# A change to a kernel

A Trainium2 kernel in Tile. Each change is traced through the code before it is run; then its result is given, and at the end why.

## The inputs

From the reference program:

~~~python
D_MODEL = 2048
BATCH = 1
SEQ = 512
DEPTH = 1
DEC_BATCH = 1
DEC_SEQ = 32
PAST_LEN = 128
CHUNK = 64
MEM_LEN = 256
RET_HEADS = 8
RET_HEAD_DIM = 128
RET_WIDTH = RET_HEADS * RET_HEAD_DIM
GMLP_GROUPS = 4
GMLP_GROUP_DIM = 128
GMLP_WIDTH = GMLP_GROUPS * GMLP_GROUP_DIM
GMLP_CHUNK = 128
XA_HEADS = 4
XA_HEAD_DIM = 128
XA_WIDTH = XA_HEADS * XA_HEAD_DIM
MIX_WIDTH = RET_WIDTH + GMLP_WIDTH + XA_WIDTH
IN_WIDTH = 4 * RET_WIDTH + 3 * GMLP_WIDTH + 2 * XA_WIDTH
ROPE_BASE = 10000.0
EPS = 1e-6
kernel_name = "hybrid_retention_gmlp_memxattn_stream_step"
_first_inputs = setup_inputs
_narrow_inputs = setup_inputs
_drawn_inputs = setup_inputs
def setup_inputs(seed: int = 0) -> dict:
    key = jax.random.key(seed)
    ks = jax.random.split(key, 20)
    f32 = jnp.float32
    nrm = lambda k, shape, scale: jax.random.normal(k, shape, f32) * scale
    return {
        "x_prompt": nrm(ks[0], (BATCH, SEQ, D_MODEL), 1.0),
        "x_sample": nrm(ks[1], (DEC_BATCH, DEC_SEQ, D_MODEL), 1.0),
        "mem_prompt": nrm(ks[2], (BATCH, MEM_LEN, D_MODEL), 1.0),
        "state_ret": nrm(ks[3], (DEPTH, DEC_BATCH, RET_HEADS, RET_HEAD_DIM, RET_HEAD_DIM), 0.5),
        "cache_mem_k": nrm(ks[4], (DEPTH, DEC_BATCH, MEM_LEN, XA_HEADS, XA_HEAD_DIM), 1.0),
        "cache_mem_v": nrm(ks[5], (DEPTH, DEC_BATCH, MEM_LEN, XA_HEADS, XA_HEAD_DIM), 1.0),
        "g_norm": 1.0 + nrm(ks[6], (DEPTH, D_MODEL), 0.02),
        "w_in": nrm(ks[7], (DEPTH, D_MODEL, IN_WIDTH), D_MODEL ** -0.5),
        "g_ret": 1.0 + nrm(ks[8], (DEPTH, RET_WIDTH), 0.02),
        "g_gmlp": 1.0 + nrm(ks[9], (DEPTH, GMLP_WIDTH), 0.02),
        "w_s": nrm(ks[10], (DEPTH, GMLP_GROUPS, GMLP_CHUNK, GMLP_CHUNK), GMLP_CHUNK ** -0.5),
        "b_s": 1.0 + nrm(ks[11], (DEPTH, GMLP_GROUPS, GMLP_CHUNK), 0.02),
        "g_mem": 1.0 + nrm(ks[12], (DEPTH, D_MODEL), 0.02),
        "w_mem_kv": nrm(ks[13], (DEPTH, D_MODEL, 2 * XA_WIDTH), D_MODEL ** -0.5),
        "w_out": nrm(ks[14], (DEPTH, MIX_WIDTH, D_MODEL), MIX_WIDTH ** -0.5),
        "g_final": 1.0 + nrm(ks[15], (D_MODEL,), 0.02),
    }
def setup_inputs(seed=0):
    import zlib
    import numpy as np
    out = dict(_first_inputs(seed))
    spreads = {}
    factors = {}
    for name, (base, spread) in spreads.items():
        noise = np.random.default_rng([zlib.crc32(name.encode()), seed]).standard_normal(out[name].shape)
        drawn = base * np.exp(spread * noise) if base else spread * noise
        out[name] = __import__('jax').numpy.asarray(drawn.astype(out[name].dtype))
    for name, factor in factors.items():
        out[name] = (out[name] * factor).astype(out[name].dtype)
    return out
def setup_inputs(seed=0):
    out = dict(_narrow_inputs(seed))
    wider = {'g_ret': 9.13, 'g_gmlp': 3.22, 'b_s': 11.68, 'g_mem': 3.26, 'g_final': 3.09}
    for name, times in wider.items():
        mean = out[name].mean()
        out[name] = (mean + times * (out[name] - mean)).astype(out[name].dtype)
    return out
def setup_inputs(seed=0):
    import zlib
    import numpy as np
    out = dict(_drawn_inputs(seed))
    spreads = {}
    factors = {}
    for name, (base, spread) in spreads.items():
        noise = np.random.default_rng([zlib.crc32(name.encode()), seed]).standard_normal(out[name].shape)
        drawn = base * np.exp(spread * noise) if base else spread * noise
        out[name] = __import__('jax').numpy.asarray(drawn.astype(out[name].dtype))
    for name, factor in factors.items():
        out[name] = (out[name] * factor).astype(out[name].dtype)
    return out
~~~

## The kernel

This version passes the check below. Parts that the changes do not touch are left out, as marked.

~~~python
from contextlib import ExitStack
from itertools import chain, zip_longest
import concourse.bass as bass
import concourse.tile as tile
from concourse import mybir
from concourse._compat import with_exitstack
F32 = mybir.dt.float32
F32R = mybir.dt.float32r
AF = mybir.ActivationFunctionType
ALU = mybir.AluOpType
AX = mybir.AxisListType
P = 128
D = 2048
KT = 16
TP = 512
TS = 32
T = TP + TS
TH = T // 2
RH = 8
GG = 4
XH = 4
MEM = 256
EPS = 1e-6
DH = 128
KS = 8
# ... lines 26 to 28 left out
PAIRS = ([(f"xa{h}", C_AQ + h * P, C_AG + h * P) for h in range(XH)]
# ... lines 30 to 32 left out
NO = 8
CAT = (["xa0", "xa1", "xa2", "xa3", "r4", "r5", "g0", "g2"] + ["r0", "r1", "r2", "r3", "r6", "r7", "g1", "g3"])
ORDER = [n for n, _, _ in PAIRS] + [f"o{i}" for i in range(NO)]
K_ID, K_TRI, K_KA, K_KD, K_KS, K_QD, K_QD2, K_COS, K_SIN, K_ALL = (
    0, 128, 256, 264, 272, 280, 288, 296, 840, 1384)
G_MEM, G_NORM, G_RET, G_FIN, G_ALL = 0, KT, 2 * KT, 2 * KT + RH, 3 * KT + RH
def constant_table():
# ... lines 40 to 48 left out
    t[:64, K_COS:K_COS + T] = np.cos(ang)
    t[64:, K_COS:K_COS + T] = np.cos(ang)
    t[:64, K_SIN:K_SIN + T] = -np.sin(ang)
    t[64:, K_SIN:K_SIN + T] = np.sin(ang)
    g = np.array(GAMMA, np.float64)[None, :]
    s = DH ** -0.5
# ... lines 55 to 57 left out
    t[:, K_KS:K_KS + RH] = s * g ** (TS - 1 - jj)
    t[:, K_QD:K_QD + RH] = g ** (jj + 1)
# ... lines 60 to 62 left out
def step_kernel(ctx: ExitStack, tc: tile.TileContext, a, o):
    nc = tc.nc
    fixed = [True]
    def put(instruction):
        if fixed[0]:
            tc.keep_in_program_order(instruction)
    def copy(out, in_, scale=1.0):
        put(nc.scalar.activation(out=out, in_=in_, func=AF.Copy, scale=scale))
    def tt(out, in0, in1, op):
        put(nc.vector.tensor_tensor(out=out, in0=in0, in1=in1, op=op))
    def stt(out, in0, scalar, in1, op0, op1):
        put(nc.vector.scalar_tensor_tensor(out=out, in0=in0, scalar=scalar, in1=in1, op0=op0, op1=op1))
    def matmul(out, lhsT, rhs, start, stop, **more):
        put(nc.tensor.matmul(out, lhsT=lhsT, rhs=rhs, start=start, stop=stop, **more))
    const = ctx.enter_context(tc.tile_pool(name="const", bufs=1))
    wp = ctx.enter_context(tc.tile_pool(name="wp", bufs=3))
    ap = ctx.enter_context(tc.tile_pool(name="ap", bufs=1))
    dp = ctx.enter_context(tc.tile_pool(name="dp", bufs=1, space=bass.MemoryType.DRAM))
    pmm = ctx.enter_context(tc.tile_pool(name="pmm", bufs=2, space=bass.MemoryType.PSUM))
    psm = ctx.enter_context(tc.tile_pool(name="psm", bufs=2, space=bass.MemoryType.PSUM))
    ct = const.tile([P, K_COS], F32, name="ct")
    gall = const.tile([P, G_ALL], F32, name="gall")
# ... lines 85 to 90 stand in the diff
    cat = [dp.tile([P, 2, KS, TH], F32, name=f"cat{i}") for i in range(2)]
    cats = {b: dp.tile([P, KS, TH], F32, name=f"cat{b}") for b in ("S1", "S2", "S3", "S4")}
    def halves(x):
        return x.rearrange("p (g t) -> p g t", g=2)
    def keep(name, x):
        k = CAT.index(name)
        nc.sync.dma_start(out=cat[k // KS][:, :, k % KS], in_=halves(x))
    def acc(tag, name):
        return pmm.tile([P, 512], F32, tag=tag, name=name)
    def small(name):
        return psm.tile([P, 1024], F32, tag="sm", name=name)
    def tokens(t):
        return P if t < 4 else TS
    def token_tiles(t0, t1):
        return [(t, min(t + P, t1)) for t in range(t0, t1, P)]
    def rsqrt(out, in_, n):
        nc.gpsimd.tensor_tensor(out=out, in0=in_, in1=mhalf[0:n, 0:1].to_broadcast([n, in_.shape[1]]), op=ALU.pow)
    def split(hi, lo, src):
        copy(hi, src)
        tt(lo, src, hi.bitcast(F32), ALU.subtract)
    A = {}
    def new_block(b, name):
        at = "S3" if b == "21" else b
        if b == "S4":
            t = ap.tile([P, 2, KS, TH], F32R, tag="S4", name=f"{name}S4")
            A[b] = [t[:, 0], t[:, 1]]
        else:
            A[b] = [ap.tile([P, KS, TH], F32R, tag=f"{at}{u}", name=f"{name}{b}{u}") for u in "hl"]
        return A[b]
    def raw_weight(name):
        return wp.tile([P, KS, 2, P], F32, tag="raw", name=name, bufs=3)
    def unit(name, shape=None):
        shape = shape or [P, KS, P]
        return (wp.tile(shape, F32R, tag="whi", name=f"h_{name}", bufs=3), wp.tile(shape, F32R, tag="wlo", name=f"l_{name}", bufs=3))
    W = {}
    def load_half(i, half):
# ... lines 127 to 136 stand in the diff
        r1, r2 = w[0], w[1]
        if key == "t2":
            tt(r1[:, :, 0, :], r1[:, :, 1, :], r1[:, :, 0, :], ALU.subtract)
            w["T2"] = wp.tile([P, KS, P], F32, tag="tmp", name=f"{name}T2", bufs=1)
            tt(w["T2"], r2[:, :, 1, :], r1[:, :, 0, :], ALU.subtract)
            return w["T2"]
        if key == "t1":
            tt(r2[:, :, 0, :], r2[:, :, 0, :], w["T2"], ALU.subtract)
            return r1[:, :, 0, :]
        if key == "t3":
            tt(r1[:, :, 1, :], r2[:, :, 1, :], r1[:, :, 1, :], ALU.subtract)
            return r1[:, :, 1, :]
# ... lines 149 to 155 stand in the diff
    def begin():
        if len(begun) < len(units):
            name, key = units[len(begun)]
            load_half(ORDER.index(name), 0)
            load_half(ORDER.index(name), 1)
            src = sources(name, key)
            u = unit(f"{name}{key}")
            copy(u[0], src)
            begun.append((src, u))
    def ahead():
        if done[0] < len(units):
            if done[0] == len(begun):
                begin()
            name, key = units[done[0]]
            src, u = begun[done[0]]
            tt(u[1], src, u[0].bitcast(F32), ALU.subtract)
            W[name][key] = u
            done[0] += 1
            begin()
    def multiply(ps, w, x, start, middle=None):
        for k in range(KS):
            if middle and k == 3:
                middle()
            for j, (ww, xx) in enumerate(((w[0], x[0]), (w[0], x[1]), (w[1], x[0]))):
                matmul(ps[:, 0:TH], lhsT=ww[:, k, :], rhs=xx[:, k, :], start=start and k == 0 and j == 0,
                                 stop=k == KS - 1 and j == 2, skip_group_check=True)
    def product(ps, name, key, b, start, middle=None):
        ahead()
        multiply(ps, W[name][key], A[b], start, middle)
    def part(name):
        return wp.tile([P, TH], F32, tag="part", name=name, bufs=3)
    def project(name, make, other=iter(()), drain=True):
        i = ORDER.index(name)
        load_half(i + 1, 0)
        x0 = make(f"{name}_0")
        y, x = acc("Y", f"{name}y"), acc("X", f"{name}x")
        product(y, name, "11", "11", True)
        u1 = part(f"{name}u1")
        copy(u1, y[:, 0:TH])
        next(other, None)
        product(x, name, "21", "12", True)
        tt(x0[:, 0:TH], u1, x[:, 0:TH], ALU.add)
        next(other, None)
        product(y, name, "t2", "S2", False)
        u2 = part(f"{name}u2")
        copy(u2, y[:, 0:TH])
        next(other, None)
        z = acc("X", f"{name}z")
        product(z, name, "t1", "S1", True)
        p5 = part(f"{name}p5")
        copy(p5, z[:, 0:TH])
        next(other, None)
        product(y, name, "t3", "S3", False)
        x1 = make(f"{name}_1")
        tt(x1[:, TH:T], p5, y[:, 0:TH], ALU.add)
        load_half(i + 1, 1)
        next(other, None)
        product(z, name, "22", "S4", False)
        tt(x1[:, 0:TH], u2, z[:, 0:TH], ALU.add)
        next(other, None)
        product(y, name, "t4", "22", False)
        copy(x0[:, TH:T], y[:, 0:TH])
        if drain:
            for _ in other:
                pass
        return x0, x1
    def together(*parts):
# ... lines 223 to 229 stand in the diff
            matmul(ps[0:t1 - t0, at + i:at + i + 1], lhsT=x[:, t0:t1], rhs=ones[:, 0:1], start=start and i == 0, stop=stop,
                             skip_group_check=True)
    def token_factors(sums, name):
        n, m = sums.shape
        r = const.tile([P, 8], F32, tag="factors", name=name, bufs=2)
        put(nc.vector.tensor_scalar(out=r[0:n, 0:m], in0=sums, scalar1=1.0 / D, scalar2=EPS, op0=ALU.mult, op1=ALU.add))
        rsqrt(r[0:n, 0:m], r[0:n, 0:m], n)
        return r
    def diagonals(r, n, m, pool, name):
        d = pool.tile([n, m, n], F32, name=name)
        tt(d, ident[0:n, 0:n].unsqueeze(1).to_broadcast([n, m, n]), r[0:n, 0:m].unsqueeze(2).to_broadcast([n, m, n]),
           ALU.mult)
        return d
    def to_all_partitions(ps, d):
        n, m, _ = d.shape
        for i in range(0, m, 4):
            k = min(4, m - i)
            matmul(ps[:, i * n:(i + k) * n], lhsT=ones[0:n, :], rhs=d[0:n, i:i + k].rearrange("p i t -> p (i t)"),
                   start=True, stop=True)
# ... lines 249 to 251 left out
    warm = small("warm")
    for _ in range(11):
        matmul(warm[:, 0:P], lhsT=ones, rhs=ones, start=True, stop=True)
    def plain(name, end, between):
        ps = {}
        for j, (k, c, g) in enumerate(((0, 0, 0), (0, 1, 0), (0, 1, 1), (0, 0, 1), (1, 0, 0), (1, 1, 0), (1, 1, 1), (1, 0, 1))):
            if j % 2 == 0:
                ahead()
            if k == 0:
                ps[c, g] = acc("YX"[j % 2], f"{name}p{j}")
            multiply(ps[c, g], W[name][f"{k + 1}{c + 1}"], A[f"{g + 1}{k + 1}"], k == 0)
            if k == 1:
                end(c, g, ps[c, g])
            between(j)
    with tc.tile_pool(name="mkv", bufs=1, reuse_waits="tile") as mkv, ExitStack() as ctx_x:
        mkT_p = mkv.tile([P, XH, MEM], F32, name="mkT_p")
        mv_p = mkv.tile([P, 2, 512], F32, name="mv_p")
        pb = ctx_x.enter_context(tc.tile_pool(name="pb", bufs=1, reuse_waits="tile"))
        with tc.tile_pool(name="pa", bufs=1, reuse_waits="tile") as pa:
# ... lines 271 to 279 stand in the diff
                nc.sync.dma_start(out=xk[k0 // KS][:, :, k0 % KS:k0 % KS + k1 - k0], in_=a["xH"][:, :, k0:k1])
            def load_kv(which, q, pieces=1, tag=None):
                if tag:
                    r = ap.tile([P, 4, 512], F32, tag=tag, name=f"{which}{q}")
                else:
                    r = wp.tile([P, 4, 512], F32, tag="raw", name=f"{which}{q}", bufs=3)
                n = 4 // pieces
                for u in range(0, 4, n):
                    if which == "wk" and q == 0:
                        load_mem(u, u + n)
                    nc.sync.dma_start(out=r[:, u:u + n].rearrange("p k c -> p (k c)"),
                                      in_=a[which][q, :, u * 512:(u + n) * 512])
                return r
            def unit_kv(name, src):
                u = unit(name, [P, 2, 512])
                split(u[0], u[1], src)
                return u
            def halve(x, k):
                while k > 2:
                    k //= 2
                    tt(x[:, 0:k], x[:, 0:k], x[:, k:2 * k], ALU.add)
                s = part("sqm")[:, 0:MEM]
                tt(s, x[:, 0], x[:, 1], ALU.add)
                return s
            xt = {}
# ... lines 305 to 324 stand in the diff
                    u = slice(k, k + 4)
                    split(hi[:, u], lo[:, u], src[:, u])
            mem_tiles = token_tiles(0, MEM)
            wk = [load_kv("wk", 0, 2)]
            load_mem(4, 8)
            wk.append(load_kv("wk", 1))
            load_mem(8, 12)
# ... lines 332 to 353 stand in the diff
                i, ks = u // 4, slice(u % 4 * 2, u % 4 * 2 + 2 * n)
                put(nc.scalar.activation(out=mem[i][:, ks], in_=mem[i][:, ks], func=AF.Square))
            def key_unit(u):
                i, k0 = u // 4, u % 4 * 2
                if u < 8:
                    w, src = unit(f"k{u}", [P, 2, 512]), wk[u // 2][:, u % 2 * 2:u % 2 * 2 + 2]
                    if u:
                        copy(w[0], src)
                    for k in (k0, k0 + 1):
                        copy(mm[i][0][:, k], mem[i][:, k], scale=gm[:, KS * i + k:KS * i + k + 1])
                    if not u:
                        copy(w[0], src)
                    tt(w[1], src, w[0].bitcast(F32), ALU.subtract)
                    for k in (k0, k0 + 1):
                        stt(mm[i][1][:, k], mem[i][:, k], gm[:, KS * i + k:KS * i + k + 1], mm[i][0][:, k].bitcast(F32),
                            ALU.mult, ALU.subtract)
                    ku[u] = w
                if u in (2, 4):
                    square_mem(u - 2, 2)
            vu = {}
            def value_unit(v):
                if v < 8:
                    vu[v] = unit_kv(f"v{v}", wv[v // 2][:, v % 2 * 2:v % 2 * 2 + 2])
            kps = [acc(tag, f"k{h}") for h, tag in enumerate("YXYX")]
            key_unit(0)
            for u in range(8):
                key_unit(u + 1)
# ... lines 381 to 392 stand in the diff
                            matmul(kps[h][:, 0:MEM], lhsT=ku[u][wi][:, k - 2 * u, h * P:(h + 1) * P],
                                   rhs=mm[k // KS][mi][:, k % KS], start=k + j == 0, stop=k == KT - 1 and j == 2)
            vps = small("vps")
            def value(v, part=None):
                for k in range(2 * v, 2 * v + 2) if part is None else (2 * v + part,):
                    for m in range(2):
                        for j, (mi, wi) in enumerate(((0, 0), (0, 1), (1, 0))):
                            matmul(vps[:, m * 512:(m + 1) * 512],
                                   lhsT=mm[k // KS][mi][:, k % KS, m * P:(m + 1) * P], rhs=vu[v][wi][:, k - 2 * v],
# ... lines 402 to 495 stand in the diff
                yield
            sums_left = last_sums()
        with tc.tile_pool(name="px", bufs=1, reuse_waits="tile") as px:
            def attend(h, aq, sg):
                hs = slice(h * P, (h + 1) * P)
                mkT_s = px.tile([P, MEM], F32, tag="mk", name=f"mk{h}")
                nc.sync.dma_start(out=mkT_s, in_=a["ck"][:, h])
                silu2(sg, px.tile([P, T], F32, tag="th", name=f"xth{h}"))
                yield
                pr = px.tile([P, 5, MEM], F32, tag="pr", name=f"pr{h}")
                st = px.tile([P, 3, 5], F32, tag="st", name=f"st{h}", bufs=2)
                for (t0, t1) in ((0, 4), (4, 5)):
                    n = tokens(t0)
                    ps = small(f"sc{h}_{t0}")
                    for t in range(t0, t1):
                        matmul(ps[0:n, (t - t0) * MEM:(t - t0 + 1) * MEM],
                                         lhsT=aq[:, t * P:t * P + n], rhs=mkT_p[:, h] if t < 4 else mkT_s, start=True, stop=True)
                    put(nc.vector.tensor_reduce(
# ... lines 514 to 542 stand in the diff
                    matmul(ps[:, 0:TP], lhsT=mv_p[:, m, hs], rhs=pT[m][:, 0:TP], start=(m == 0), stop=(m == 1))
                for m in range(2):
                    matmul(ps[:, TP:T], lhsT=mv_s[:, m], rhs=pT[m][:, TP:T], start=(m == 0), stop=(m == 1))
                tt(sg, ps[:, 0:T], sg, ALU.mult)
                keep(f"xa{h}", sg)
            other = sums_left
            for h in range(XH):
                other = chain(other, attend(h, *pair))
                if h + 1 < XH:
                    pair = project(f"xa{h + 1}", lambda name: px.tile([P, T], F32, tag="X", name=f"X{name}", bufs=3), other, False)
                    fixed[0] = False
            for _ in other:
                pass
    with tc.tile_pool(name="pr", bufs=1, reuse_waits="tile") as pr_:
        stats = [pr_.tile([P, 5, 8], F32, name=f"stats{i}") for i in range(2)]
        for s_ in stats:
            nc.vector.memset(s_, 1.0)
        def tmp(name):
            return pr_.tile([P, 5, P], F32, tag="tmp", name=name, bufs=3)
        def flat(t):
            return t.rearrange("p t e -> p (t e)")[:, 0:T]
# ... lines 564 to 569 stand in the diff
            copy(sw[64:128], x[0:64])
            tt(x, x, cos, ALU.mult)
            tt(sw, sw, sin, ALU.mult)
            tt(x, x, sw, ALU.add)
        first_k = pr_.tile([P, 5, P], F32, tag="kn", name="kN0")
        first_v = pr_.tile([P, 5, P], F32, tag="v", name="vN0", bufs=2)
        qk_places = [pr_.tile([P, 5, P], F32, name=f"qk_{i}") for i in range(4)]
        vg_places = [pr_.tile([P, 5, P], F32, name=f"vg_{i}") for i in range(3)]
        for x in qk_places + vg_places:
            nc.gpsimd.memset(x[:, 4, TS:P], 0.0)
        kept = {}
        def scores(h, q, k):
# ... lines 582 to 584 left out
            for _ in range(3):
                yield
            ps = small(f"s{h}")
            for t in range(5):
                nc.tensor.matmul(ps[:, t * P:(t + 1) * P], lhsT=k[:, t, :], rhs=q[:, t, :], start=True, stop=True)
            sT = tmp(f"sT{h}")
            stt(sT, ps[:, 0:5 * P].rearrange("p (t i) -> p t i", t=5), ct[:, K_KA + h:K_KA + h + 1],
                tri.unsqueeze(1).to_broadcast([P, 5, P]), ALU.mult, ALU.mult)
            yield
            pk = small(f"pk{h}")
# ... lines 595 to 597 left out
            copy(kN[:, 0:4, :], pk[:, 0:512].rearrange("p (t e) -> p t e", t=4), scale=ct[:, K_KD + h:K_KD + h + 1])
            copy(kN[:, 4, :], pk[:, 512:640], scale=ct[:, K_KS + h:K_KS + h + 1])
            kept[h] = (q, sT, kN)
        def retain(h, x, sg):
            q, sT, kN = kept.pop(h)
            gam = GAMMA[h]
            silu2(flat(sg), flat(tmp(f"th{h}")))
            yield
            pv = small(f"pv{h}")
# ... lines 607 to 613 stand in the diff
                nc.tensor.matmul(pu[:, t * P:(t + 1) * P], lhsT=kN[:, t, :], rhs=v[:, t, :], start=True, stop=True)
            S = pr_.tile([P, 6, P], F32, tag="S", name=f"S{h}")
            nc.sync.dma_start(out=S[:, 4, :], in_=a["state_ret"][h])
            copy(S[:, 0, :], pu[:, 0:P])
            for t in range(1, 4):
                stt(S[:, t, :], S[:, t - 1, :], gam ** P, pu[:, t * P:(t + 1) * P], ALU.mult, ALU.add)
            stt(S[:, 5, :], S[:, 4, :], gam ** TS, pu[:, 512:640], ALU.mult, ALU.add)
# ... lines 621 to 624 left out
            po = small(f"po{h}")
# ... lines 626 to 630 left out
            s_ = stats[h % 2]
            bn = pr_.tile([P, 5, 6], F32, tag="bn", name=f"bn{h}", bufs=2)
            for t in range(5):
                n = tokens(t)
                nc.vector.bn_stats(out=bn[0:n, t, :], in_=po[0:n, t * P:(t + 1) * P])
                nc.vector.bn_aggr(out=s_[0:n, t, 0:2], in_=bn[0:n, t, :])
            nc.vector.tensor_scalar(out=s_[:, :, 2], in0=s_[:, :, 1], scalar1=ct[:, K_QD2 + h:K_QD2 + h + 1],
# ... lines 638 to 645 stand in the diff
                                        scalar2=s_[:, t, 4:5], op0=ALU.subtract, op1=ALU.mult)
            yield
            pt = small(f"pt{h}")
            for t in range(5):
                nc.tensor.transpose(pt[:, t * P:(t + 1) * P], on[:, t, :], ident)
            sg = flat(sg)
            stt(sg, pt[:, 0:T], gret[:, h:h + 1], sg, ALU.mult, ALU.mult)
# ... lines 653 to 661 left out
        gv0 = const.tile([P, 2, T], F32, tag="cs", name="Xgv0")
        gvT = list(project("gv0", lambda name: gv0[:, int(name[-1]), :], other, False))
    with tc.tile_pool(name="pg", bufs=1, reuse_waits="tile") as pg:
# ... lines 665 to 670 left out
        def make(name):
            return pg.tile([P, T], F32, tag="X", name=f"X{name}", bufs=5)
        def cat_sums(k):
            c = pg.tile([P, 2, 2, TH], F32, tag="c", name=f"cats{k}", bufs=2)
# ... lines 675 to 678 left out
            for b, x in zip(("S1", "S2", "S3", "S4"), (b22, b11, b21, b12)):
                nc.sync.dma_start(out=cats[b][:, k], in_=x)
        def sums(b11, b21, b12, b22, out):
            s1, s2, s3, s4 = out
            tt(s1, b21, b22, ALU.add)
            tt(s3, b11, b21, ALU.subtract)
            tt(s2, s1, b11, ALU.subtract)
            tt(s4, b12, s2, ALU.subtract)
# ... lines 687 to 693 left out
        tt(wsT, wsT, tri.unsqueeze(1).to_broadcast([P, GG, P]), ALU.mult)
        def rows_of_v():
            stats = {}
            for t in range(6):
                if t < 5:
                    n = tokens(t)
                    pv = small(f"gv{t}")
                    for g in range(GG):
                        nc.tensor.transpose(pv[0:n, g * P:(g + 1) * P], gvT[g][:, t * P:t * P + n], ident)
# ... lines 703 to 713 stand in the diff
                    tt(gvN[0:n, t - 1, :], gvN[0:n, t - 1, :], gg_bc[0:n], ALU.mult)
                yield
            nc.sync.dma_start(out=o["state_v"], in_=gvN[0:TS, 4, :])
        K7 = KS - 1
        def load_block(b):
            hi, lo = new_block(b, "C")
            src = cats[b] if b in cats else cat[int(b[1]) - 1][:, int(b[0]) - 1]
            nc.sync.dma_start(out=lo[:, 0:K7].bitcast(F32), in_=src[:, 0:K7])
        def split_block(b):
            hi, lo = A[b]
            for u in (slice(0, 4), slice(4, K7)):
                split(hi[:, u], lo[:, u], lo[:, u].bitcast(F32))
        def split_last(b, x):
            split(A[b][0][:, K7], A[b][1][:, K7], x)
        def load(b):
            return lambda: load_block(b)
        def cut(b):
            return lambda: split_block(b)
        def total(k):
            return lambda: cat_sums(k)
# ... lines 734 to 739 stand in the diff
                nc.tensor.matmul(sp[:, t * P:t * P + n], lhsT=gvN[0:n, t, g * P:(g + 1) * P], rhs=wsT[0:n, g, 0:n],
                                 start=True, stop=True)
# ... lines 742 to 751 stand in the diff
                keep(f"g{g}", gate)
            yield
        others = [together(rows_of_v(), in_turn((), (total(2),), (), (total(3),))),
                  in_turn((), (), (total(4),), (), (), (total(5),)),
                  in_turn((), (), (), (total(6),)),
                  in_turn((load("11"),), (load("12"), cut("11")), (load("S2"),), (load("S1"),), (load("21"),),
                          (load("S4"), cut("21")))]
        steps = iter(())
        for g in range(GG):
            gu, gate = project(f"gg{g}", make, together(steps, others[g]))
            steps = gate_steps(g, gu, gate)
        load_block("22")
        split_last("11", gates[2][:, 0:TH])
        split_last("21", gates[2][:, TH:T])
        for _ in steps:
            pass
        zfirst = const.tile([P, 2, 2, TH], F32, tag="cs", name="z0")
        x7 = {f"{g + 1}{i + 1}": gates[2 + i][:, g * TH:(g + 1) * TH] for i in range(2) for g in range(2)}
        nc.sync.dma_start(out=zfirst, in_=a["xH"][:, :, 0:2])
        s7 = pg.tile([P, 4, TH], F32, tag="c", name="s7", bufs=2)
        def between(j):
            if j == 0:
                split_last("12", x7["12"])
                split_block("12")
                load_half(ORDER.index("o1"), 0)
            elif j == 1:
                split_last("22", x7["22"])
                split_block("22")
            elif j == 2:
                load_block("S3")
                sums(x7["11"], x7["21"], x7["12"], x7["22"], [s7[:, i] for i in range(4)])
            elif j == 3:
                split_block("S2")
                split_last("S2", s7[:, 1])
            elif j == 4:
                load_half(ORDER.index("o1"), 1)
            elif j == 5:
# ... lines 789 to 801 left out
    with tc.tile_pool(name="po", bufs=1, reuse_waits="tile") as po_:
        zT = po_.tile([P, 2, KT, TH], F32, name="zT")
        ss = const.tile([P, 2, T], F32, tag="cs", name="ss")
# ... lines 805 to 842 left out
        for fp in range(1, NO):
# ... lines 844 to 848 left out
            def add(c, g, ps):
# ... lines 850 to 949 left out
~~~

## The check

Each version is built for the chip and then run in the instruction-level simulator with its race detector on. The run must end, and the outputs must be finite and agree with the reference within bounds. A version can fail by a data race, a semaphore race, a deadlock, NaN or inf, wrong values, a read of memory that it has not written, or a refusal by the build. The simulator fills memory that was never written with NaN and refuses most reads of bytes that still belong to an earlier tile. Tile gives a tile its slot at its first write; tiles of one tag take their slots in the order in which the code first writes them, while other ready work may be reordered; a deadlock over slots is found when the kernel is built.

## Change 1, to the kernel above

~~~diff
--- before.py
+++ after.py
@@ -85,6 +85,8 @@
     gm, gn = gall[:, G_MEM:G_MEM + KT], gall[:, G_NORM:G_NORM + KT]
     gret, gfin = gall[:, G_RET:G_RET + RH], gall[:, G_FIN:G_FIN + KT]
     mhalf = const.tile([P, 8], F32, name="mhalf")
+    r_bc = const.tile([P, T], F32, name="r_bc")
+    rt = const.tile([P, 4, 5], F32, name="rt")
     ones = const.tile([P, P], F32, name="ones")
     ident = ct[:, K_ID:K_ID + P]
     tri = ct[:, K_TRI:K_TRI + P]
@@ -127,10 +129,7 @@
         if i < len(ORDER):
             w = W.setdefault(ORDER[i], {})
             if half not in w:
-                if i + half == 0:
-                    w[half] = ap.tile([P, KS, 2, P], F32, tag="S3h", name="wxa0_0")
-                else:
-                    w[half] = raw_weight(f"w{ORDER[i]}_{half}")
+                w[half] = raw_weight(f"w{ORDER[i]}_{half}")
                 nc.sync.dma_start(out=w[half].rearrange("p k b c -> p (k b c)"), in_=a["w"][i, half])
     def sources(name, key):
         w = W[name]
@@ -149,7 +148,7 @@
         return {"11": r1[:, :, 0, :], "12": r1[:, :, 1, :], "21": r2[:, :, 0, :], "22": r2[:, :, 1, :],
                 "t4": r2[:, :, 0, :]}[key]
     SEVEN = ("11", "21", "t2", "t1", "t3", "22", "t4")
-    FOUR = {"xa0": (), "o0": ("11", "12", "21", "22"),
+    FOUR = {"xa0": ("11", "12", "21", "22"), "o0": ("11", "12", "21", "22"),
             f"o{NO - 1}": ("11", "21", "t2", "t1", "22", "t3", "t4")}
     units = [(n, key) for n in ORDER for key in FOUR.get(n, SEVEN)]
     begun, done = [], [0]
@@ -223,7 +222,8 @@
         for steps in zip_longest(*parts):
             yield
     def silu2(x, th):
-        put(nc.scalar.activation(out=th, in_=x, func=AF.Tanh, scale=0.5))
+        tt(th, x, r_bc, ALU.mult)
+        put(nc.scalar.activation(out=th, in_=th, func=AF.Tanh, scale=0.5))
         stt(x, th, 1.0, x, ALU.add, ALU.mult)
     def token_sums(ps, at, x, tiles, start, stop):
         for i, (t0, t1) in enumerate(tiles):
@@ -271,9 +271,8 @@
             mem = [ap.tile([P, KS, MEM], F32, tag=f"12{u}", name=f"mem{u}") for u in "hl"]
             mm = [[ap.tile([P, KS, MEM], F32R, tag=f"S{2 - i}{u}", name=f"mm{i}{u}") for u in "hl"] for i in range(2)]
             rm_bc = pa.tile([P, MEM], F32, name="rm_bc")
-            r_bc = pa.tile([P, T], F32, name="r_bc")
             xk = [ap.tile([P, 2, KS, TH], F32, tag="S4", name="x0"), pb.tile([P, 2, KS, TH], F32, name="x1")]
-            ssx = pa.tile([P, 6], F32, name="ssx")
+            ssx = pa.tile([P, 5], F32, name="ssx")
             def load_mem(k0, k1):
                 nc.sync.dma_start(out=mem[k0 // KS][:, k0 % KS:k0 % KS + k1 - k0], in_=a["mem"][:, k0:k1])
             def load_x(k0, k1):
@@ -305,20 +304,13 @@
             def load_tokens(t):
                 n = tokens(t)
                 if t < 4:
-                    xt[t] = ap.tile([P, D], F32, tag=("S3h", "S3l", "11h", "11l")[t], name=f"xt{t}")
-                    nc.sync.dma_start(out=xt[t], in_=a["x"][t * P:t * P + n])
+                    xt[t] = ap.tile([P, D], F32, tag=("S1h", "S1l", "S2h", "S2l")[t], name=f"xt{t}")
                 else:
-                    xt[t] = (wp.tile([TS, D // 2], F32, tag="tmp", name="xt4a", bufs=1),
-                             const.tile([TS, D // 2], F32, tag="cs", name="xt4b"))
-                    for i, x in enumerate(xt[t]):
-                        nc.sync.dma_start(out=x, in_=a["x"][t * P:t * P + n, i * D // 2:(i + 1) * D // 2])
+                    xt[t] = pa.tile([TS, D], F32, name="xt4")
+                nc.sync.dma_start(out=xt[t], in_=a["x"][t * P:t * P + n])
             def square_x(t):
-                if t < 4:
-                    put(nc.scalar.activation(out=xt[t], in_=xt[t], func=AF.Square, accum_out=ssx[:, t:t + 1]))
-                else:
-                    for i, x in enumerate(xt[t]):
-                        put(nc.scalar.activation(out=x, in_=x, func=AF.Square, accum_out=ssx[0:TS, t + i:t + i + 1]))
-                    tt(ssx[0:TS, t:t + 1], ssx[0:TS, t:t + 1], ssx[0:TS, t + 1:t + 2], ALU.add)
+                n = tokens(t)
+                put(nc.scalar.activation(out=xt[t], in_=xt[t], func=AF.Square, accum_out=ssx[0:n, t:t + 1]))
             def block(b, src):
                 hi, lo = new_block(b, "A")
                 for k in range(0, KS, 4):
@@ -332,22 +324,16 @@
             wk.append(load_kv("wk", 2))
             load_mem(12, 16)
             wk.append(load_kv("wk", 3, 1, "22h"))
-            load_tokens(0)
-            load_tokens(1)
-            wv = [load_kv("wv", 0, 1, "22l")]
-            nc.sync.dma_start(out=ct, in_=a["table"][:, 0:K_COS])
-            load_tokens(4)
-            load_tokens(2)
-            wv.append(load_kv("wv", 1))
-            load_tokens(3)
-            wv.append(load_kv("wv", 2))
+            wv = [load_kv("wv", 0, 1, "22l"), load_kv("wv", 1)]
             load_x(0, 4)
             load_x(4, 8)
-            wv.append(load_kv("wv", 3))
+            wv.append(load_kv("wv", 2, 1, "S3h"))
+            load_x(8, 12)
             load_half(0, 0)
-            load_x(8, 12)
+            load_x(12, 16)
+            wv.append(load_kv("wv", 3, 1, "S3l"))
             load_half(0, 1)
-            load_x(12, 16)
+            nc.sync.dma_start(out=ct, in_=a["table"][:, 0:K_COS])
             put(nc.vector.memset(ssx, 1.0))
             ku = {}
             def square_mem(u, n):
@@ -381,12 +367,9 @@
                 if u == 4:
                     part0 = halve(mem[0], KS)
                 elif u == 6:
-                    square_x(0)
                     value_unit(0)
-                    square_x(1)
                 elif u == 7:
                     value_unit(1)
-                    square_x(4)
                 for k in range(2 * u, 2 * u + 2):
                     for h in range(XH):
                         for j, (wi, mi) in enumerate(((0, 0), (1, 0), (0, 1))):
@@ -402,94 +385,100 @@
                                    start=(k == 0 and j == 0), stop=(k == KT - 1 and j == 2))
             def scale_x(i, k0, k1):
                 for k in range(k0, k1):
-                    stt(xk[i][:, :, k], xk[i][:, :, k], gn[:, KS * i + k:KS * i + k + 1], halves(r_bc), ALU.mult, ALU.mult)
-            def split_x(i, k0, k1):
-                if k0 == 0:
-                    new_block(f"1{i + 1}", "A")
-                h = A[f"1{i + 1}"]
-                split(h[0][:, k0:k1], h[1][:, k0:k1], xk[i][:, 0, k0:k1])
+                    copy(xk[i][:, :, k], xk[i][:, :, k], scale=gn[:, KS * i + k:KS * i + k + 1])
+            (h11, h21), (h12, h22) = ((x[:, 0], x[:, 1]) for x in xk)
             value_unit(2)
+            scale_x(0, 0, 4)
             value(0)
-            square_x(2)
             value_unit(3)
+            square_mem(4, 2)
+            scale_x(0, 4, 8)
             value(1)
-            square_x(3)
             value_unit(4)
-            r = token_factors(ssx[:, 0:5], "r")
+            block("11", h11)
             value(2)
-            square_mem(4, 2)
-            d = diagonals(r, P, 5, pa, "r_d")
             value_unit(5)
+            square_mem(6, 2)
+            scale_x(1, 0, 4)
             value(3)
-            value(4, 0)
-            ps = small("r_ps")
-            to_all_partitions(ps, d)
-            copy(r_bc, ps[:, 0:T])
-            value(4, 1)
-            square_mem(6, 2)
-            scale_x(0, 0, 4)
             value_unit(6)
             for h in range(XH):
                 copy(mkT_p[:, h], kps[h][:, 0:MEM])
+            part1 = halve(mem[1], KS)
+            scale_x(1, 4, 8)
+            value(4)
+            value_unit(7)
+            block("12", h12)
             value(5)
-            value_unit(7)
-            scale_x(0, 4, 8)
+            ahead()
             value(6)
-            split_x(0, 0, 4)
-            split_x(0, 4, 8)
+            ahead()
+            block("21", h21)
             value(7)
             first = const.tile([P, 2, T], F32, tag="cs", name="Xxa0")
             pair = first[:, 0, :], first[:, 1, :]
-            (h11, h21), (h12, h22) = ((x[:, 0], x[:, 1]) for x in xk)
-            fps = {}
-            def first_products(i, c, g):
-                if i == 0:
-                    fps[c, g] = acc("YX"[c], f"xa0p{c}{g}")
-                for k in range(KS):
-                    matmul(fps[c, g][:, 0:TH], lhsT=W["xa0"][i][:, k, c, :], rhs=xk[i][:, g, k],
-                           start=i + k == 0, stop=i * k == KS - 1)
-                if i:
-                    copy(pair[c][:, g * TH:(g + 1) * TH], fps[c, g][:, 0:TH])
-            load_half(1, 0)
-            load_half(1, 1)
-            first_products(0, 0, 1)
-            scale_x(1, 0, 4)
-            scale_x(1, 4, 8)
-            first_products(0, 1, 1)
-            block("22", h22)
-            part1 = halve(mem[1], KS)
-            first_products(0, 0, 0)
-            split_x(1, 0, 4)
-            split_x(1, 4, 8)
-            ahead()
-            first_products(0, 1, 0)
-            tt(h11, h11, h21, ALU.subtract)
-            ps = small("rm_ps")
-            token_sums(ps, 512, part0, mem_tiles, True, False)
-            token_sums(ps, 512, part1, mem_tiles, False, True)
-            rm = token_factors(ps[:, 512:514], "rm")
-            tt(h21, h21, h22, ALU.add)
-            d = diagonals(rm, P, 2, pa, "rm_d")
-            ahead()
-            block("S1", h21)
-            first_products(1, 0, 1)
-            for m in range(2):
-                copy(mv_p[:, m], vps[:, m * 512:(m + 1) * 512], scale=rm[:, m:m + 1])
-            first_products(1, 1, 1)
-            to_all_partitions(ps, d)
-            copy(rm_bc, ps[:, 0:MEM])
-            tt(h22, h22, h11, ALU.subtract)
-            for h in range(XH):
-                tt(mkT_p[:, h], mkT_p[:, h], rm_bc, ALU.mult)
-            block("S2", h22)
-            first_products(1, 0, 0)
-            nc.sync.dma_start(out=o["cache_k"], in_=mkT_p)
-            nc.sync.dma_start(out=o["cache_v"].rearrange("(m p) c -> p m c", p=P), in_=mv_p)
-            first_products(1, 1, 0)
+            rs = {}
+            def first_end(c, g, ps):
+                copy(pair[c][:, g * TH:(g + 1) * TH], ps[:, 0:TH])
+            def first_between(j):
+                if j == 0:
+                    load_half(1, 0)
+                    load_half(1, 1)
+                    for t in (0, 1, 2, 3, 4):
+                        load_tokens(t)
+                    block("22", h22)
+                elif j == 1:
+                    tt(h11, h11, h21, ALU.subtract)
+                    rs["ps"] = ps = small("rm_ps")
+                    token_sums(ps, 512, part0, mem_tiles, True, False)
+                    token_sums(ps, 512, part1, mem_tiles, False, True)
+                    rs["rm"] = rm = token_factors(ps[:, 512:514], "rm")
+                    tt(h21, h21, h22, ALU.add)
+                    rs["rm_d"] = diagonals(rm, P, 2, pa, "rm_d")
+                elif j == 2:
+                    to_all_partitions(rs["ps"], rs["rm_d"])
+                    tt(h22, h22, h11, ALU.subtract)
+                    copy(rm_bc, rs["ps"][:, 0:MEM])
+                    for m in range(2):
+                        copy(mv_p[:, m], vps[:, m * 512:(m + 1) * 512], scale=rs["rm"][:, m:m + 1])
+                    for t in range(2):
+                        square_x(t)
+                elif j == 3:
+                    tt(h12, h12, h22, ALU.subtract)
+                    square_x(2)
+                elif j == 4:
+                    square_x(3)
+                    square_x(4)
+                    r = token_factors(ssx, "r")
+                    block("S3", h11)
+                    put(nc.vector.tensor_copy(out=rt[:, 0], in_=r[:, 0:5]))
+                    for i, f in ((1, DH ** -0.5), (2, 0.5)):
+                        put(nc.vector.tensor_scalar(out=rt[:, i], in0=r[:, 0:5], scalar1=f, scalar2=None, op0=ALU.mult))
+                    tt(rt[:, 3], rt[:, 0], rt[:, 0], ALU.mult)
+                    rs["r_d"] = diagonals(r, P, 5, pa, "r_d")
+                elif j == 5:
+                    ps = small("r_ps")
+                    to_all_partitions(ps, rs["r_d"])
+                    copy(r_bc, ps[:, 0:T])
+                    block("S2", h22)
+                elif j == 6:
+                    block("S1", h21)
+                    for h in range(XH):
+                        tt(mkT_p[:, h], mkT_p[:, h], rm_bc, ALU.mult)
+                    nc.sync.dma_start(out=o["cache_k"], in_=mkT_p)
+                    nc.sync.dma_start(out=o["cache_v"].rearrange("(m p) c -> p m c", p=P), in_=mv_p)
+            ps = {}
+            for j, (k, c, g) in enumerate((k, c, g) for k in range(2) for c in range(2) for g in range(2)):
+                if k == 0:
+                    ps[c, g] = acc("YX"[j % 2], f"xa0p{j}")
+                multiply(ps[c, g], W["xa0"][f"{k + 1}{c + 1}"], A[f"{g + 1}{k + 1}"], k == 0)
+                if k == 1:
+                    first_end(c, g, ps[c, g])
+                if j % 2:
+                    ahead()
+                first_between(j)
             def last_sums():
-                block("S3", h11)
                 yield
-                tt(h12, h12, h22, ALU.subtract)
                 yield
                 block("S4", h12)
                 put(nc.vector.tensor_scalar(out=gret, in0=gret, scalar1=0.5, scalar2=None, op0=ALU.mult))
@@ -514,29 +503,29 @@
                         out=st[0:n, 0, t0:t1],
                         in_=ps[0:n, 0:(t1 - t0) * MEM].rearrange("p (t m) -> p t m", m=MEM),
                         axis=AX.X, op=ALU.max, negate=True))
-                    put(nc.vector.tensor_scalar(out=st[0:n, 0, t0:t1], in0=st[0:n, 0, t0:t1], scalar1=DH ** -0.5,
-                                            scalar2=None, op0=ALU.mult))
+                    tt(st[0:n, 0, t0:t1], st[0:n, 0, t0:t1], rt[0:n, 1, t0:t1], ALU.mult)
                     for t in range(t0, t1):
                         put(nc.scalar.activation(out=pr[0:n, t, :], in_=ps[0:n, (t - t0) * MEM:(t - t0 + 1) * MEM],
-                                             func=AF.Exp, bias=st[0:n, 0, t:t + 1], scale=DH ** -0.5,
+                                             func=AF.Exp, bias=st[0:n, 0, t:t + 1], scale=rt[0:n, 1, t:t + 1],
                                              accum_out=st[0:n, 1, t:t + 1]))
                     put(nc.vector.reciprocal(out=st[0:n, 2, t0:t1], in_=st[0:n, 1, t0:t1]))
-                    put(nc.vector.tensor_scalar(out=st[0:n, 2, t0:t1], in0=st[0:n, 2, t0:t1], scalar1=0.5, scalar2=None,
-                                                op0=ALU.mult))
+                    tt(st[0:n, 2, t0:t1], st[0:n, 2, t0:t1], rt[0:n, 2, t0:t1], ALU.mult)
                     for t in range(t0, t1):
                         copy(pr[0:n, t, :], pr[0:n, t, :], scale=st[0:n, 2, t:t + 1])
                 yield
                 yield
                 mv_s = px.tile([P, 2, P], F32, tag="mk", name=f"mv{h}")
                 nc.sync.dma_start(out=mv_s, in_=a["cv"][:, :, hs])
-                pT = []
+                pT, pss = [], []
                 for m in range(2):
                     ps = small(f"pT_ps{h}_{m}")
                     for t in range(5):
                         n = tokens(t)
                         put(nc.tensor.transpose(ps[:, t * P:t * P + n], pr[0:n, t, m * P:(m + 1) * P], ident[0:n, 0:n]))
-                    pT.append(px.tile([P, T], F32, tag=("pT", "th")[m], name=f"pT{h}{m}"))
-                    copy(pT[m], ps[:, 0:T])
+                    pss.append(ps)
+                for m in range(2):
+                    pT.append(pr.rearrange("p t m -> p (t m)")[:, m * T:(m + 1) * T])
+                    copy(pT[m], pss[m][:, 0:T])
                 yield
                 ps = small(f"ao{h}")
                 for m in range(2):
@@ -564,6 +553,8 @@
         cs = const.tile([P, 2, T], F32, tag="cs", name="cs")
         nc.scalar.dma_start(out=cs, in_=a["table"][:, K_COS:].rearrange("p (u t) -> p u t", u=2))
         cos, sin = cs[:, 0, :], cs[:, 1, :]
+        for x in (cos, sin):
+            tt(x, x, r_bc, ALU.mult)
         def rope(x, name):
             sw = flat(tmp(f"sw_{name}"))
             copy(sw[0:64], x[64:128])
@@ -607,7 +598,8 @@
             for t in range(5):
                 nc.tensor.transpose(pv[:, t * P:(t + 1) * P], x[:, t, :], ident)
             v = pr_.tile([P, 5, P], F32, tag="v", name=f"vN{h}", bufs=2) if h else first_v
-            copy(v, pv[:, 0:5 * P].rearrange("p (t e) -> p t e", t=5))
+            for t in range(5):
+                copy(v[:, t, :], pv[:, t * P:(t + 1) * P], scale=rt[:, 0, t:t + 1])
             yield
             pu = small(f"pu{h}")
             for t in range(5):
@@ -638,8 +630,7 @@
                                     scalar2=EPS, op0=ALU.mult, op1=ALU.add)
             rsqrt(s_[:, :, 3], s_[:, :, 2], P)
             yield
-            nc.vector.tensor_scalar(out=s_[:, :, 4], in0=s_[:, :, 3], scalar1=ct[:, K_QD + h:K_QD + h + 1],
-                                    scalar2=None, op0=ALU.mult)
+            stt(s_[:, :, 4], s_[:, :, 3], ct[:, K_QD + h:K_QD + h + 1], rt[:, 0], ALU.mult, ALU.mult)
             on = tmp(f"on{h}")
             for t in range(5):
                 nc.vector.tensor_scalar(out=on[:, t, :], in0=po[:, t * P:(t + 1) * P], scalar1=s_[:, t, 0:1],
@@ -703,11 +694,13 @@
                     bn = pg.tile([P, 12], F32, tag="bn", name=f"gbn{t}", bufs=2)
                     nc.vector.bn_stats(out=bn[0:n, 0:6], in_=pv[0:n, 0:512])
                     nc.vector.bn_aggr(out=bn[0:n, 6:8], in_=bn[0:n, 0:6])
-                    nc.vector.tensor_scalar(out=bn[0:n, 8:9], in0=bn[0:n, 7:8], scalar1=EPS, scalar2=None, op0=ALU.add)
+                    nc.vector.tensor_scalar(out=bn[0:n, 8:9], in0=bn[0:n, 7:8], scalar1=rt[0:n, 3, t:t + 1], scalar2=EPS,
+                                            op0=ALU.mult, op1=ALU.add)
                     rsqrt(bn[0:n, 9:10], bn[0:n, 8:9], n)
                     stats[t] = pv, bn
                 if t > 0:
                     (pv, bn), n = stats.pop(t - 1), tokens(t - 1)
+                    tt(bn[0:n, 9:10], bn[0:n, 9:10], rt[0:n, 0, t - 1:t], ALU.mult)
                     stt(bn[0:n, 10:11], bn[0:n, 6:7], -1.0, bn[0:n, 9:10], ALU.mult, ALU.mult)
                     nc.scalar.activation(out=gvN[0:n, t - 1, :], in_=pv[0:n, 0:512], func=AF.Identity,
                                          bias=bn[0:n, 10:11], scale=bn[0:n, 9:10])
@@ -734,6 +727,7 @@
         gates = {}
         def gate_steps(g, gu, gate):
             silu2(gate, pg.tile([P, T], F32, tag="th", name=f"gth{g}"))
+            tt(gate, gate, r_bc, ALU.mult)
             sp = small(f"sp{g}")
             for t in range(5):
                 n = tokens(t)
@@ -742,10 +736,11 @@
             yield
             s = pg.tile([P, T], F32, tag="s", name=f"s{g}")
             b = bs_bc[:, g * P:(g + 1) * P]
+            stt(gu, gu, 0.5, r_bc, ALU.mult, ALU.mult)
             tt(s[:, 0:TP].rearrange("p (t i) -> p t i", t=4), sp[:, 0:TP].rearrange("p (t i) -> p t i", t=4),
                b.unsqueeze(1).to_broadcast([P, 4, P]), ALU.add)
             tt(s[:, TP:T], sp[:, TP:T], b[:, 0:TS], ALU.add)
-            stt(gu, gu, 0.5, s, ALU.mult, ALU.mult)
+            tt(gate, gate, s, ALU.mult)
             tt(gate, gu, gate, ALU.mult)
             gates[g] = gate
             if g < 2:
~~~

### Trace

1. Hunks in order.
- `r_bc` [P,T] moves to `const`, and `rt` [P,4,5] is new there.
- `load_half`: the xa0 half 0 goes to tag "raw" (bufs=3) instead of "S3h".
- `FOUR["xa0"]` gains four units on "whi"/"wlo" (bufs=3).
- `silu2` multiplies by `r_bc` into `th`.
- `ssx` becomes [P,5].
- `load_tokens` uses tags S1h, S1l, S2h, S2l; `xt4` is in `pa`.
- Load order: wv2 on "S3h", wv3 on "S3l", `ct` last.
- The u loop drops `square_x`.
- `scale_x` becomes an ACT copy; xa0 goes through `multiply` with `first_between`; PSUM tags Y, X, sm.
- `attend`: scales come from `rt`; `pT` aliases `pr`.
- cos, sin, v, `s_`, bn and the gate take `rt` or `r_bc`.

2. Does "raw" cycle? Write order: wk0, wk1, wk2, wv1, xa0_0, xa0_1, xa1_0, xa1_1. wv1 needs wk0 free (k0, k1). xa0_0 needs wk1 free (k2, k3), xa0_1 needs wk2 free (k4, k5). Their mem loads are issued earlier. `ct` comes last, and its first printed use in this phase is `ident` at j=1. xa1_0 needs wv1 (v2, v3), long read. xa1_1 needs a slot from xa0_0, whose last read is the `tt` of unit "12" in the second `ahead()`, before the loop. No cycle forms.

3. Units. Sequence on whi: k0..k7, v0..v7, xa0 11, 12, 21, 22, xa1 11, 21, t2. First `ahead()`, after `value(5)`: hi 11 needs v5 free, hi 12 needs v6. `value(6)` is written later but runs on PE and needs only v6, which `value_unit(6)` made earlier. Second `ahead()`: lo 12 needs v6 done; hi 21 waits on ACT for `value(7)`, whose v7 was split earlier, so `block("21")` is merely delayed. In the loop:
- j=0,1 use "11"; j=2,3 use "12", both done.
- `ahead()` at j=1 finishes 21 and begins 22 in the slot of 11, whose last multiply is j=1.
- j=3 finishes 22 and begins xa1 11 in the slot of 12.
- j=5 finishes xa1 11, j=7 finishes xa1 21.
The passing code also entered `project` two units ahead, and the count here matches it.

4. `ap` tags, all bufs=1.
- 12h/l hold `mem`: `square_mem` 0, 2, 4, 6 and both `halve` precede `block("12")`.
- `new_block` maps "21" to S3h/S3l, held by wv2 and wv3; `value_unit(5)` and `(7)` precede it.
- 22h/l: wk3 and wv0 are dead by j=0.
- xt0..3 take the slots of `mm`, whose last reader is `value(7)`. These SP waits need only earlier instructions.
- `block("S3")` at j=4 wants the slot of A["21"]. With g=1, k=0 the readers are j=1 and j=3; j=5 and j=7 read "22". The slot is free.
- `block("S2")` at j=5 follows `square_x(2)`, `(3)`; `block("S1")` at j=6 follows `square_x(0)`, `(1)`.
- `block("S4", h12)`: tag S4 holds `xk[0]`, last read by the S3 and S1 blocks; h12 lies in `xk[1]`.
Each slot is released before it is asked for.

5. Sums. j=1: h11=b11−b21, h21=b21+b22. j=2: h22=S1−... needs checking: `tt(h22, h22, h11, subtract)` gives b22−b11+b21, equal to s1−b11 in `sums`. j=3: h12=b12−S2. Every plain block is split before its source is overwritten (`block("22")` at j=0). These match `sums`.

6. PSUM. Y and X have two slots each; j=0..3 take four, and `kps` was copied out before `value(4)`. sm: warm, vps, rm_ps, then r_ps at j=5, when vps and rm_ps were both read at j=2. In `token_sums` only the first matmul in the bank of column 512 has `start`; `to_all_partitions` writes bank 0. In `attend`, both pT_ps tiles are live together: two slots, and their copies need no third tile. No `yield` lies between them.

7. Initialisation. `ssx` is memset to 1.0, so rows 32..127 of column 4 are finite, and `r[:, 0:5]` and all four `rt` planes are written on 128 rows at j=4. `r_ps` covers columns 0:640; `r_bc` takes 0:544 at j=5. The first `silu2` runs in `attend(0)`, after the loop. `part0` and `part1` use two of three "part" slots until j=1. No early read appears.

8. The `pT` alias. `pr` flat has 1280 columns; pT0 is 0:544, pT1 is 544:1088. All ten transposes are written before the copies, on the same tile, so Tile tracks the write after read. The copies write all 128 partitions. The ao matmuls read only those ranges.

9. Values, with projections now unscaled by r.
- silu2: th=tanh(0.5·r·x), x=(th+1)·x, which is 2·silu/r per token.
- Attention: exp scale r·DH^-0.5 per query row, bias −max times the same, r>0. `rt[:,2]`=0.5r restores the gate's missing r and the half. In [dh, token] layout the product is right.
- Retention: cos and sin carry r, so q and k are scaled; v is scaled per token partition. `s_[:,:,4]` gains r per token, which supplies the gate's factor through `on`. The states use the scaled kN and v.
- gMLP v: variance·r²+EPS, rstd·r, then the bias uses the updated `bn[9:10]`. This is correct, once per tile.
- Gate: `gate·r_bc` completes silu, gu·0.5·r, times s.
- Residual: `zfirst` reloads raw `xH`, untouched.
The xa0 product uses the three-term f32r split used for all other units.

10. Operands. ACT pointer scales `rt[0:n,1,t:t+1]` and `gn[...]` are fp32 [n,1] in SBUF. The new two-input DVE ops start at partition 0 on both inputs. The `tensor_scalar` with `rt[0:n,3,t:t+1]` and `EPS` mixes a pointer and an immediate, which the Trainium skill's "DVE: scalar operands, raw-bit mode, write accounting and state across instructions" describes as allowed, the immediate being fp32. The `stt` on `s_[:, :, 4]` has shape [P,5] against `rt[:,0]` [P,5]. None reads two PSUM tensors.

11. Space, per partition. `const` grows 2176+80 bytes (96 padded) for the whole kernel. `pa` loses 2176 and gains `xt4`, [32,2048] fp32, 8192 bytes; that phase grows about 8.3 KB. `px` loses tag pT (2176), so attention is about even. The `pr` and `pg` phases grow about 2.3 KB. The printed base is large: `ap` has tags 11, 12, 22, S1, S2, S3 at 2×8704 plus S4 17408, 121856 bytes. `wp` has raw 24576, whi and wlo 24576, tmp 4096, part 3264, 56512 bytes. Together 178368. In the pa phase: `mkv` 4096+4096, `pb` 17408, total 203968. `const` before: ct 1184, gall 224, mhalf 32, ones 512, cs 4352, factors 64, 6368, total 210336. `pa` before: rm_bc 1024, r_bc 2176, ssx 32, r_d 2560, rm_d 1024, 6816, total 217152.

12. That figure exceeds 208 KiB = 212992, yet the passing code builds. It lies below 224 KiB = 229376, so the usable limit here sits between 217152 and 229376; the "≈208 KiB" of "SBUF — State Buffer" assumes a 16 KiB descriptor scratch, and the printed kernel issues no GpSimd DMA. After the change: 217152+8192+96 = 225440, 3936 bytes under 229376. Lines 249 to 251 and the reserve size are left out. The printed tiles fit the physical partition.

13. Weighing. No slot cycle, early read or value error follows from the printed lines. The riskiest access is `block("S3", h11)` at j=4 over A["21"], closed by `A[f"{g + 1}{k + 1}"]` reading "21" only at j=1 and j=3. The open risk is a refusal for space, with under 4 KB of margin in the pa phase. A pass is forecast, with a refusal second.

Verdict before the run: it passes the check (chance of passing: 62 in 100).

### Result

The version passed the check.

## Why change 1 passed

A near version deadlocked:

~~~text
DeadlockException: Deadlock detected!
Tile wxa2_1_1046 (needed by I-1047, InstDMACopy from kernel.py::133) is waiting for a slot of tag 'raw' of pool 'wp' (bufs=3); all of that tag's slots are held by wxa1_0_632, wxa1_1_634, wxa2_0_906.
Tile h_xa121_753 (needed by I-755, InstActivation from kernel.py::70) is waiting for a slot of tag 'whi' of pool 'wp' (bufs=3); all of that tag's slots are held by h_xa021_581, h_xa022_604, h_xa111_690.
If the tiles on a line above must be live at the same time, raise bufs= for their tag or give some of them another tag.
  line 928, in kernel: with tile.TileContext(nc) as tc:
~~~

From that version to this one:

~~~diff
--- before.py
+++ after.py
@@ -468,5 +468,14 @@
                     nc.sync.dma_start(out=o["cache_k"], in_=mkT_p)
                     nc.sync.dma_start(out=o["cache_v"].rearrange("(m p) c -> p m c", p=P), in_=mv_p)
-            plain("xa0", first_end, first_between)
+            ps = {}
+            for j, (k, c, g) in enumerate((k, c, g) for k in range(2) for c in range(2) for g in range(2)):
+                if k == 0:
+                    ps[c, g] = acc("YX"[j % 2], f"xa0p{j}")
+                multiply(ps[c, g], W["xa0"][f"{k + 1}{c + 1}"], A[f"{g + 1}{k + 1}"], k == 0)
+                if k == 1:
+                    first_end(c, g, ps[c, g])
+                if j % 2:
+                    ahead()
+                first_between(j)
             def last_sums():
                 yield
~~~

The tightest place is tag "whi" (bufs=3), which now also carries four xa0 units. The rule comes from the code: each `ahead()` ends in `begin()`, whose `copy(u[0], src)` takes a new "whi" slot one unit further on.

Two `ahead()` calls precede the loop, so "11" and "12" are done and "21" is begun. The inline loop uses "11" at j=0,1, "12" at j=2,3, "21" at j=4,5 and "22" at j=6,7, and calls `ahead()` after `multiply` under `if j % 2`. Each new hi then takes a slot whose last multiply is already written: "22" after j=1, xa1 "11" after j=3, xa1 "21" after j=5, xa1 "t2" after j=7.

The near version calls `plain`, with `ahead()` before `multiply` at even j and the order "11", "12", "12", "11", "21", "22", "22", "21". Its `ahead()` at j=4 asks for `h_xa121_753` while `h_xa021_581`, `h_xa022_604` and `h_xa111_690` hold the slots, as the message says. "22" is freed after j=6 and "21" after j=7. Program order on ScalarE puts that copy before later ScalarE work, among it `square_x(3)` and `square_x(4)` of j=4. These feed `token_factors(ssx, "r")` and `r_d`, which the `to_all_partitions` matmuls of j=5 read, and TensorE runs those before the multiply of j=6. The message does not name this part of the cycle; it follows from the printed lines. The "raw" wait likely follows from it.

On a chip. No chip run of this version is shown, and a pass in the simulator leaves that open.

The trace in hindsight. The forecast was right. Step 3 decided it, by running `ahead()` against the three "whi" slots.

Step 3 holds at "also entered `project` two units ahead": the earlier code's two `ahead()` calls finished xa1 "11" and "21" and began "t2", and this version reaches the same state at j=7.

Step 11 omits `xt4`'s predecessor only in tags already counted; its sums recount correctly: 121856, 56512, 217152, 225440.

Step 12 rested on left-out lines and guessed the reserve; "issues no GpSimd DMA" covers printed lines only. The pass settles the space doubt: the build accepted the kernel. Step 2's first use of `ct` also covers printed lines only.

To carry over: when a prefetch helper such as `ahead()` takes slots of a tag with few buffers, and a change moves its calls or reorders the consumers, list for each call which tile it allocates and check that the last reader of a held slot is written before it, or at least depends neither on that call's `copy` nor on work that program order puts behind it.
